# Two post-norm transformer layers with mixed attention and gated feed-forward

A Trainium2 kernel in raw Bass, and a series of changes to it. Each change is traced through the code, then its result is given.

The kernel streams the weights of two layers in chunks, all but the first through `raw`, and splits each chunk into a high part `whi` on the scalar engine and a low part `wlo` on the vector engine, so that PE can form products from three passes. Layer 0 runs the A and B heads and layer 1 the sixteen C heads; `norm` adds the residual, normalises the rows and, except the last time, hands them to PE for transposing, and a gated feed-forward follows each attention. In layer 1, PE interleaves projection work with four rounds of two head pairs over 22 slots: scores, then softmax on the scalar and vector engines, then transposes, then values gathered in `bank[3]`. The eight PSUM banks are reused from stage to stage. Counting semaphores such as `scores_done`, `pnorm_ready`, `probT_ready`, `pv_done`, `oThi_ready` and `oTlo_ready` order the engines.

## The inputs

The reference program's inputs, by name, type and shape:

~~~text
x: float32 [1, 256, 1024]
even_w_in: float32 [1, 1024, 2500]
even_kv_norm: float32 [1, 128]
even_w_uk: float32 [1, 8, 64, 128]
even_w_uv: float32 [1, 8, 128, 64]
even_w_out: float32 [1, 1024, 1024]
odd_w_in: float32 [1, 1024, 3072]
odd_w_out: float32 [1, 1024, 1024]
ln_mix_g: float32 [2, 1024]
ln_mix_b: float32 [2, 1024]
ffn_gate: float32 [2, 1024, 2816]
ffn_up: float32 [2, 1024, 2816]
ffn_down: float32 [2, 2816, 1024]
ln_ffn_g: float32 [2, 1024]
ln_ffn_b: float32 [2, 1024]
~~~

## The kernel

This version passes the check below. Parts that the changes do not touch are left out, as marked.

~~~python
from contextlib import ExitStack
import concourse.bass as bass
from concourse import mybir
F32 = mybir.dt.float32
F32R = mybir.dt.float32r
ALU = mybir.AluOpType
ACT = mybir.ActivationFunctionType
AX_X = mybir.AxisListType.X
P = 128
D = 1024
S = 256
KT = D // P
DH = 64
A_HEADS, B_HEADS, C_HEADS, I_HEADS = 8, 8, 16, 4
GH = 4
TOPK = min(256, S // 4)
DFF = -(-8 * D // (3 * 256)) * 256
FT = DFF // P
PAIRS = FT // 2
ALPHA = (2 * 2) ** 0.25
LN_EPS, RMS_EPS = 1e-5, 1e-6
CW = 2048
HW = CW // 2
RING, RAW = 6, 2
AHEAD = 4
L0_IN, L0_OUT, L0_FFN = 0, 10, 14
ORDER = (0, 1, 4, 5, 6, 2, 7, 8, 3, 9, 12, 10, 13, 11)
# ... lines 28 to 33 left out
CHUNKS = L1_FFN + 3 * PAIRS
NORM_CHUNK = (L0_OUT + 3, L1_IN - 1, L1_OUT + 3, CHUNKS - 1)
NEG = -1e30
MASKED = -1e38
TAKEN = -3e38
TRI = 3 * P
def build(nc, x, xT, stream, w_uk, w_uv, kv_norm, ln_rows, consts, out):
    with ExitStack() as ctx:
        def sb(name, shape, dt=F32):
            return ctx.enter_context(nc.sbuf_tensor(name, shape, dt))
        def sem(name):
            return ctx.enter_context(nc.semaphore(name))
# ... lines 46 to 70 left out
        bank = [ctx.enter_context(nc.psum_tensor(f"bank{b}", [P, 512], F32)) for b in range(8)]
# ... lines 72 to 83 left out
        FIRST = [slice(i * CW // 2, (i + 1) * CW // 2) for i in range(2)]
        QUARTER = [slice(i * CW // 4, (i + 1) * CW // 4) for i in range(4)]
# ... lines 86 to 89 left out
        idx = scratch[:, 4, :]
        wq_i = small[:, 64:72].rearrange("p (t i) -> p t i", t=2)
        m8 = small[:, 72:88].rearrange("p (t e) -> p t e", t=2)
        nmax = small[:, 0:8].rearrange("p (b t) -> p b t", b=4)
        rsum = small[:, 8:16].rearrange("p (b t) -> p b t", b=4)
        rinv = small[:, 16:24].rearrange("p (b t) -> p b t", b=4)
        stats = small[:, 128:152].rearrange("p (t c) -> p t c", t=2)
        mv = small[:, 152:156].rearrange("p (t c) -> p t c", t=2)
        lnv = small[:, 156:158]
        rstd = small[:, 158:160]
        msq = small[:, 160:162]
        eps = small[:, 162:164]
        raw_loaded = [[sem(f"raw_loaded{i}{j}") for j in range(2)] for i in range(RAW)]
# ... lines 103 to 141 left out
        Z_AT, R_AT, BV_AT = {0: 0, 5: 1, 8: 2, 11: 3}, {2: 0, 7: 1, 10: 2, 13: 3}, {5: 0, 10: 1, 12: 2, 15: 3}
        S_AT, T_AT, AV_AT = {5: 0, 8: 1, 11: 2, 13: 3}, {8: 0, 11: 1, 13: 2, 15: 3}, {10: 0, 12: 1, 15: 2, 16: 3}
        EARLY = (0, 5, 11)
        BOTH_AT = (10, 12)
        SLOTS1 = 22
        FILL1 = [(4 + s // 2, s % 2) for s in range(SLOTS1)]
        C_START = (0, 5, 10, 15)
        CS_AT = {u: r for r, u in enumerate(C_START)}
        CL_AT = {u + e: 2 * r + e for r, u in enumerate(C_START) for e in range(2)}
        CT_AT = {u + 4: r for r, u in enumerate(C_START)}
        CV_AT = {u + 5: r for r, u in enumerate(C_START)}
        A_PAIRS, B_PAIRS, C_PAIRS = A_HEADS // 2, B_HEADS // 2, C_HEADS // 2
        PV = {}
        for s in range(SLOTS0):
            for kind, at in (("B", BV_AT), ("A", AV_AT)):
                if s in at:
                    PV[kind, at[s]] = len(PV)
        for j in range(C_PAIRS):
            PV["C", j] = len(PV)
        SOFT_PV = [PV["A", j] for j in range(A_PAIRS)] + [PV["C", j] for j in range(C_PAIRS)]
        LOOPS = (PAIRS - 3) // 2
        WARM = 11
        FF_SLOT = [t % 4 for t in range(FT - 2)] + [4, 5]
        TR_BANK = (4, 0, 4)
        def o_place(kind, j):
            if kind == "C":
                return bank[3], j % 2, j
            if kind == "A":
                return (bank[6], 0, j) if j < 2 else (bank[3], j - 2, j)
            return bank[1 if j == 3 else 6], 1, 4 + j
        def both_kts(s):
            return slice(AV_AT[s], 5 + BV_AT[s], 4 + BV_AT[s] - AV_AT[s])
        def probT_bank(n):
            return bank[(3, 0, 1, 2)[n % 4]] if n >= A_HEADS else bank[2 * (n % 2)] if n >= A_HEADS - 2 else bank[7 - n % 2]
        def score_bank(n):
            return bank[(0, 1, 6, 7)[n % 4]] if n >= A_HEADS else bank[2 + n % 2]
        def turned_pair(n, t, b):
            return bank[TR_BANK[n] + 2 * t + b // 2][:, b % 2 * S:(b % 2 + 1) * S].rearrange("p (k s) -> p k s", k=2)
        def rows_bank(t):
            return bank[t][:].rearrange("p (j g f) -> p j g f", j=2, g=2)
        def tile_bank(t):
            return 2 * ((t + 1) % 2)
        @block.sync
        def _(sp):
            half = (slice(0, HW), slice(HW, CW))
            sp.dma_start(first[:, FIRST[0]], stream[0][:, FIRST[0]]).then_inc(first_loaded[0], 16)
            for j in range(2):
                sp.dma_start(hT[:, 4 * j:4 * j + 4], xT[:, 4 * j:4 * j + 4]).then_inc(xT_loaded[j], 16)
            sp.dma_start(first[:, FIRST[1]], stream[0][:, FIRST[1]]).then_inc(first_loaded[1], 16)
            for c in range(1, L0_FFN):
                for j in range(2):
                    if c > RAW:
                        sp.wait_ge(wlo_ready, 2 * (c - RAW) + j - 1)
                    sp.dma_start(raw[:, c % RAW, half[j]], stream[ORDER[c]][:, half[j]]
                                 ).then_inc(raw_loaded[c % RAW][j], 16)
            def pairs_of_chunks(first, end):
                with sp.Fori(first // RAW, end // RAW) as i:
                    for s in range(RAW):
# ... lines 200 to 204 left out
            for c in range(L1_IN - 1, L1_OUT + 1):
                for j in range(2):
                    sp.wait_ge(wlo_ready, 2 * (c - RAW) + j - 1)
                    at = L1_IN + L1_ORDER[c - L1_IN] if L1_IN <= c < L1_OUT else c
                    sp.dma_start(raw[:, c % RAW, half[j]], stream[at][:, half[j]]).then_inc(raw_loaded[c % RAW][j], 16)
            pairs_of_chunks(L1_OUT + 1, CHUNKS)
            for t in range(2):
# ... lines 212 to 231 left out
            def zero_future(t, done, n, ready):
                blocks = t.rearrange("p (b c) -> p b c", b=3)[:, 0:3:2, :]
                pool.wait_ge(done, n)
                nc.gpsimd.affine_select(out=blocks, in_=blocks, pattern=[[0, 2], [1, P]], compare_op=ALU.is_gt,
                                        fill=0.0, base=0, channel_multiplier=-1).then_inc(ready, 1)
# ... lines 237 to 261 left out
        def _(act):
            def split_hi_half(c, j, i=0):
                act.wait_ge(raw_loaded[c % RAW][j], 16 * (c // RAW + c % RAW) + 16 * (RING // RAW) * i)
                nc.scalar.copy(whi[:, c % RING, j * HW:(j + 1) * HW], raw[:, c % RAW, j * HW:(j + 1) * HW]
                               ).then_inc(whi_ready, 1)
            def split_hi(c, i=0):
                if c >= RING or not isinstance(i, int):
                    act.wait_ge(chunk_used, c - RING + 1 + RING * i)
                for j in range(2):
                    split_hi_half(c, j, i)
            def evac_proj(c, n, dst, scale=1.0):
                act.wait_ge(chunk_used, c + 1)
                nc.scalar.activation(dst, bank[4 + n % 2][:].rearrange("p (t c) -> p t c", t=2), ACT.Copy,
                                     scale=scale).then_inc(proj_evac, 1)
            def exp_rows(n):
                act.wait_ge(max_done, 2 * n + 2)
                p = prob[:, n % 4]
                if n >= 4:
                    act.wait_ge(rinv_ready, n // 2 - 1)
                nc.scalar.activation(p[:, 0:P], p[:, 0:P], ACT.Exp, bias=nmax[:, n % 4, 0:1],
                                     accum_out=rsum[:, n % 4, 0:1])
                nc.scalar.activation(p[:, P:TRI], p[:, P:TRI], ACT.Exp, bias=nmax[:, n % 4, 1:2],
                                     accum_out=rsum[:, n % 4, 1:2]).then_inc(probs_ready, 1)
            def evac_probT(n):
                act.wait_ge(probT_done, n + 1)
                if n >= 4:
                    act.wait_ge(pv_done, SOFT_PV[(n - 4) // 2] + 1)
                nc.scalar.copy(probT[:, n % 4], probT_bank(n)[:, 0:TRI]).then_inc(probT_ready, 1)
            def evac_oT_hi(kind, j):
                o, half, kt = o_place(kind, j)
                act.wait_ge(pv_done, PV[kind, j] + 1)
                nc.scalar.copy(oThi[:, kt, :], o[:, half * S:(half + 1) * S]).then_inc(oThi_ready, 1)
            def evac_both_hi(s):
                act.wait_ge(pv_done, PV["A", AV_AT[s]] + 1)
                nc.scalar.copy(oThi[:, both_kts(s), :], bank[6][:].rearrange("p (k s) -> p k s", k=2)
                               ).then_inc(oThi_ready, 2)
            def evac_moba_hi(r):
                act.wait_ge(pv_done, PV["C", 2 * r + 1] + 1)
                nc.scalar.copy(oThi[:, 2 * r:2 * r + 2, :], bank[3][:].rearrange("p (k s) -> p k s", k=2)
                               ).then_inc(oThi_ready, 2)
            def norm_rstd(n, t):
                k = 2 * n + t
                act.wait_ge(mv_ready, k + 1)
                nc.scalar.activation(lnv[:, t:t + 1], mv[:, t, 1:2], ACT.Ln, bias=eps[:, 0:1]).then_inc(lnv_ready, 1)
                act.wait_ge(lnv_ready, k + 1)
                nc.scalar.activation(rstd[:, t:t + 1], lnv[:, t:t + 1], ACT.Exp, scale=-0.5).then_inc(rstd_ready, 1)
            def norm(n):
                norm_rstd(n, 0)
                if n == 1:
                    split_hi(NORM_CHUNK[n] + AHEAD - 1)
                for b in range(4):
                    part = (slice(None), slice(2 * b, 2 * b + 2), slice(0, P))
                    turned = turned_pair(n, 0, b)
                    act.wait_ge(tr0_done, 2 * n + b // 2 + 1)
                    nc.scalar.copy(hThi[part], turned).then_inc(hThi0_ready, 1)
                    nc.scalar.copy(hT[part], turned).then_inc(hT0_ready, 1)
                norm_rstd(n, 1)
                split_hi(NORM_CHUNK[n] + AHEAD)
                for b in range(4):
                    act.wait_ge(tr1_done, 2 * n + b // 2 + 1)
                    nc.scalar.copy(hThi[:, 2 * b:2 * b + 2, P:S], turned_pair(n, 1, b)).then_inc(hThi_ready, 1)
            act.preload_act_table_set("natural_log_exp_and_others")
            def first_quarter(i):
                act.wait_ge(first_loaded[i // 2], 16)
                nc.scalar.copy(whi[:, 0, QUARTER[i]], first[:, QUARTER[i]]).then_inc(first_hi, 1)
            first_quarter(0)
            first_quarter(1)
            for b in range(4):
                act.wait_ge(xT_loaded[b // 2], 16)
                nc.scalar.copy(hThi[:, 2 * b:2 * b + 2], hT[:, 2 * b:2 * b + 2]).then_inc(hThi_ready, 1)
            first_quarter(2)
            first_quarter(3)
            split_hi(1)
            split_hi_half(2, 0)
            act.wait_ge(chunk_used, 1)
            nc.scalar.copy(crawT, bank[4][:, S:2 * S])
            nc.scalar.copy(wT, bank[4][DH:DH + I_HEADS, 0:S])
            nc.scalar.copy(kiT[0:DH], bank[4][0:DH, 0:S])
            nc.scalar.copy(kiT[DH:P], bank[4][0:DH, 0:S]).then_inc(proj_evac, 1)
            split_hi_half(2, 1)
            split_hi_half(3, 0)
# ... lines 343 to 354 left out
                nc.scalar.activation(scratch[:, i, :], bank[i][:, 0:TRI], ACT.Relu, scale=DH ** -0.5
                                     ).then_inc(relu_done, 1)
            act.wait_ge(msq_ready, 2)
            nc.scalar.activation(lnv, msq, ACT.Ln, bias=eps[:, 1:2], scale=1.0 / P).then_inc(clnv_ready, 1)
            act.wait_ge(clnv_ready, 1)
            nc.scalar.activation(rstd, lnv, ACT.Exp, scale=-0.5).then_inc(crstd_ready, 1)
            split_hi(4)
            evac_proj(2, 2, qT[:, 0:2, :], DH ** -0.5)
            split_hi(5)
            act.wait_ge(ukT_done, 1)
            nc.scalar.copy(ukT, bank[6][:]).then_inc(ukT_ready, 1)
            act.wait_ge(ctr_done, 1)
            nc.scalar.copy(cT, bank[7][:, S:2 * S]).then_inc(cT_ready, 1)
            evac_proj(3, 3, kT[:, 0:2, :])
            act.wait_ge(kA_done, 1)
            for j in range(2):
                nc.scalar.copy(kT[:, 4 + 2 * j:6 + 2 * j, :], bank[6 + j][:].rearrange("p (k s) -> p k s", k=2)
# ... lines 372 to 382 left out
            def fill_split_hi(c, half):
                if half == 0:
                    act.wait_ge(chunk_used, c - RING + 1)
                split_hi_half(c, half)
            def stick_chain(m):
# ... lines 388 to 399 left out
            def stick_exp(m):
                for n in (2 * m, 2 * m + 1):
                    act.wait_ge(rem_done, n + 1)
                    if n >= 2:
                        act.wait_ge(pv_done, PV["B", m - 1] + 1)
                    nc.scalar.activation(stick[:, n % 2, :], bank[n % 2][:, 0:TRI], ACT.Exp).then_inc(a_exp, 1)
            def dsa_exp(j):
                exp_rows(2 * j)
                exp_rows(2 * j + 1)
# ... lines 409 to 470 left out
            def ffn(L):
                base = L0_FFN if L == 0 else L1_FFN
                ffn_rows(L, base)
                for t in (2, 3):
                    ffn_tile(L, base + t, t)
                with act.Fori(0, LOOPS) as i:
                    for j in range(2):
                        c = base + 4 + 3 * j
                        split_hi(c + AHEAD, i)
                        ffn_tile(L, c + 1, 4 + 2 * j, i)
                        ffn_tile(L, c + 2, 5 + 2 * j, i)
                c = base + 4 + RING * LOOPS
                for at in range(3):
                    more = c + at + AHEAD < CHUNKS
                    if at < 2:
                        ffn_tile(L, c + at, 4 + 4 * LOOPS + at, 0, more, at == 1)
                    elif more:
                        split_hi(c + at + AHEAD)
# ... lines 489 to 494 left out
            def evac_l1(q):
                what, g = L1_WHAT[q]
                dst = {"q": qT[:, 2 * g:2 * g + 2, :], "k": kT[:, 2 * g:2 * g + 2, :], "v": v[:, :, g * S:(g + 1) * S]}
                if q == 2:
                    act.wait_ge(norm_ready, 8)
                evac_proj(L1_IN + q, 10 + q, dst[what], DH ** -0.5 if what == "q" else 1.0)
            for q in range(4):
                split_hi(L1_IN + q + AHEAD)
                if q < 2:
                    if q == 0:
                        act.wait_ge(rows_done, 2)
                    else:
                        act.wait_ge(chunk_used, L1_IN + 2)
                    nc.scalar.copy(v[:, q, 0:2 * S], bank[4 + q][:]).then_inc(proj_evac, 1)
                else:
                    evac_l1(q)
            for s in range(SLOTS1):
                q, half = FILL1[s]
                if half == 0 and 4 < q <= 12:
                    evac_l1(q - 1)
                if s in CV_AT:
                    evac_moba_hi(CV_AT[s])
                if s in CT_AT:
                    for n in range(4 * CT_AT[s], 4 * CT_AT[s] + 4):
                        evac_probT(A_HEADS + n)
                fill_split_hi(L1_IN + q + AHEAD, half)
                if s in CL_AT:
                    exp_rows(A_HEADS + 2 * CL_AT[s])
                    exp_rows(A_HEADS + 2 * CL_AT[s] + 1)
            norm(2)
            act.preload_act_table_set("silu_and_others")
            ffn(1)
            act.preload_act_table_set("natural_log_exp_and_others")
            norm_rstd(3, 0)
            norm_rstd(3, 1)
        @block.vector
        def _(dve):
            def split_lo_half(c, j, i=0):
                cols = slice(j * HW, (j + 1) * HW)
                dve.wait_ge(whi_ready, 2 * c + j - 1 + 2 * RING * i)
                nc.vector.tensor_tensor(wlo[:, c % RING, cols], raw[:, c % RAW, cols],
                                        whi[:, c % RING, cols].bitcast(F32), ALU.subtract).then_inc(wlo_ready, 1)
            def split_lo(c, i=0):
                for j in range(2):
                    split_lo_half(c, j, i)
            def logits(n, slope, table):
                dve.wait_ge(scores_done, n + 1)
                if n >= 4:
                    dve.wait_ge(probT_done, n - 3)
                p = prob[:, n % 4]
                nc.vector.scalar_tensor_tensor(out=p, in0=table, scalar=float(slope), in1=score_bank(n)[:, 0:TRI],
                                               op0=ALU.mult, op1=ALU.add).then_inc(logits_done, 1)
                dve.wait_ge(logits_done, n + 1)
                nc.vector.tensor_reduce(nmax[:, n % 4, 0:1], p[:, 0:P], AX_X, ALU.max, negate=True
                                        ).then_inc(max_done, 1)
                nc.vector.tensor_reduce(nmax[:, n % 4, 1:2], p[:, P:TRI], AX_X, ALU.max, negate=True
                                        ).then_inc(max_done, 1)
            def normalise(j):
                b = slice(2 * (j % 2), 2 * (j % 2) + 2)
                dve.wait_ge(probs_ready, 2 * j + 2)
                if j >= 2:
                    dve.wait_ge(pnorm_ready, 2 * j - 2)
                nc.vector.reciprocal(rinv[:, b], rsum[:, b]).then_inc(rinv_ready, 1)
                dve.wait_ge(rinv_ready, j + 1)
                for n in (2 * j, 2 * j + 1):
                    p = prob[:, n % 4]
                    nc.vector.tensor_scalar(p[:, 0:P], p[:, 0:P], rinv[:, n % 4, 0:1], None, ALU.mult)
                    nc.vector.tensor_scalar(p[:, P:TRI], p[:, P:TRI], rinv[:, n % 4, 1:2], None, ALU.mult
                                            ).then_inc(pnorm_ready, 1)
            def evac_oT_lo(kind, j):
                o, half, kt = o_place(kind, j)
                dve.wait_ge(oThi_ready, PV[kind, j] + 1)
                nc.vector.tensor_tensor(oTlo[:, kt, :], o[:, half * S:(half + 1) * S], oThi[:, kt, :].bitcast(F32),
                                        ALU.subtract).then_inc(oTlo_ready, 1)
            def evac_both_lo(s):
                dve.wait_ge(oThi_ready, PV["A", AV_AT[s]] + 1)
                nc.vector.tensor_tensor(oTlo[:, both_kts(s), :], bank[6][:].rearrange("p (k s) -> p k s", k=2),
                                        oThi[:, both_kts(s), :].bitcast(F32), ALU.subtract).then_inc(oTlo_ready, 2)
            def evac_moba_lo(r):
                pairs = slice(2 * r, 2 * r + 2)
                dve.wait_ge(oThi_ready, PV["C", 2 * r + 1] + 1)
                nc.vector.tensor_tensor(oTlo[:, pairs, :], bank[3][:].rearrange("p (k s) -> p k s", k=2),
                                        oThi[:, pairs, :].bitcast(F32), ALU.subtract).then_inc(oTlo_ready, 2)
            def norm(n):
                last = n == 3
                if n == 0:
                    dve.wait_ge(x_loaded, 16)
                for t in range(2):
                    k = 2 * n + t
                    for a in range(2):
                        hh = h[:, t, a * 512:(a + 1) * 512]
                        if t and a:
                            dve.wait_ge(chunk_used, NORM_CHUNK[n] + 1)
                        else:
                            dve.wait_ge(acc_done, 3 * n + 2 * t + a + 1)
                        nc.vector.scalar_tensor_tensor(out=hh, in0=hh, scalar=ALPHA, in1=bank[4 + 2 * t + a][:],
                                                       op0=ALU.mult, op1=ALU.add).then_inc(res_done, 1)
                        dve.wait_ge(res_done, 2 * k + a + 1)
                        nc.vector.bn_stats(stats[:, t, 6 * a:6 * a + 6], hh).then_inc(stat_done, 1)
                        if n == 1 and t == 1 and a == 0:
                            split_lo_half(NORM_CHUNK[n] + AHEAD - 1, 0)
                    dve.wait_ge(stat_done, 2 * k + 2)
                    nc.vector.bn_aggr(mv[:, t], stats[:, t]).then_inc(mv_ready, 1)
                    dve.wait_ge(mv_ready, k + 1)
                    dve.wait_ge(rows_loaded, 32 * (n + 1))
                    for a in range(2):
                        cols = slice(a * 512, (a + 1) * 512)
                        nc.vector.scalar_tensor_tensor(out=h[:, t, cols], in0=h[:, t, cols], scalar=mv[:, t, 0:1],
                                                       in1=grow[:, cols], op0=ALU.subtract, op1=ALU.mult
                                                       ).then_inc(scaled, 1)
                    dve.wait_ge(rstd_ready, k + 1)
                    for a in range(2):
                        cols = slice(a * 512, (a + 1) * 512)
                        dve.wait_ge(scaled, 2 * k + a + 1)
                        nc.vector.scalar_tensor_tensor(out=h[:, t, cols], in0=h[:, t, cols],
                                                       scalar=rstd[:, t:t + 1], in1=brow[:, cols], op0=ALU.mult,
                                                       op1=ALU.add).then_inc(norm_ready, 1)
                if n == 1:
                    split_lo_half(NORM_CHUNK[n] + AHEAD - 1, 1)
                if last:
                    return
                for b in range(4):
                    part = (slice(None), slice(2 * b, 2 * b + 2), slice(P, S))
                    dve.wait_ge(hThi_ready, 4 * (n + 1) + 2 * (b // 2) + 2)
                    nc.vector.tensor_tensor(hTlo[part], turned_pair(n, 1, b), hThi[part].bitcast(F32), ALU.subtract
                                            ).then_inc(hTlo_ready, 1)
                split_lo(NORM_CHUNK[n] + AHEAD)
            def first_quarter(i):
                dve.wait_ge(first_hi, i + 1)
                nc.vector.tensor_tensor(wlo[:, 0, QUARTER[i]], first[:, QUARTER[i]],
                                        whi[:, 0, QUARTER[i]].bitcast(F32), ALU.subtract).then_inc(first_lo, 1)
            first_quarter(0)
            for b in range(4):
# ... lines 628 to 732 left out
            def ffn_tile(L, c, t, i=0, more=1, alo_first=False):
# ... lines 734 to 749 left out
                nc.vector.tensor_tensor(alo[:, FF_SLOT[t], :], aful[:, t % 2], ahi[:, FF_SLOT[t], :].bitcast(F32),
                                        ALU.subtract).then_inc(alo_ready, 1)
                if more and alo_first:
                    split_lo(c + AHEAD, i)
            def ffn(L):
                base = L0_FFN if L == 0 else L1_FFN
                ffn_rows(L, base)
                for t in (2, 3):
                    ffn_tile(L, base + t, t)
                with dve.Fori(0, LOOPS) as i:
                    for j in range(2):
                        c = base + 4 + 3 * j
                        split_lo(c + AHEAD, i)
                        ffn_tile(L, c + 1, 4 + 2 * j, i)
                        ffn_tile(L, c + 2, 5 + 2 * j, i)
                c = base + 4 + RING * LOOPS
                for at in range(3):
                    more = c + at + AHEAD < CHUNKS
                    if at < 2:
                        ffn_tile(L, c + at, 4 + 4 * LOOPS + at, 0, more, at == 1)
                    elif more:
                        split_lo(c + at + AHEAD)
            split_lo(NORM_CHUNK[0] + AHEAD - 1)
            norm(0)
            ffn(0)
            norm(1)
            for q in range(4):
                split_lo(L1_IN + q + AHEAD)
            for s in range(SLOTS1):
                q, half = FILL1[s]
                if s in CV_AT:
                    evac_moba_lo(CV_AT[s])
                if s - 1 in CL_AT:
                    normalise(A_PAIRS + CL_AT[s - 1])
                if s in CL_AT:
                    for hd in (2 * CL_AT[s], 2 * CL_AT[s] + 1):
                        logits(A_HEADS + hd, 2.0 ** (-8.0 * (hd + 1) / C_HEADS), dcaus)
                split_lo_half(L1_IN + q + AHEAD, half)
            norm(2)
            ffn(1)
            norm(3)
        @block.tensor
        def _(pe):
            mm = nc.tensor.matmul
            HT_PASSES = ((whi, hThi), (whi, hTlo), (wlo, hThi))
            AT_PASSES = ((whi, ahi), (whi, alo), (wlo, ahi))
            def chunk(c, i=0):
                pe.wait_ge(wlo_ready, 2 * c + 2 * RING * i)
            def cols_out(dst, slot, off, first=False):
                for k in range(KT):
                    if first and k % 2 == 0:
# ... lines 801 to 804 left out
                return last
            def halves_out(dst, slot, off):
                for k in range(KT):
                    mm(dst[:], whi[:, slot, off + k * P:off + (k + 1) * P],
# ... lines 809 to 812 left out
                return last
            def rows_out(dst, slot, t, n=0):
                def products(k, hi):
                    for j, (w, a) in enumerate(HT_PASSES):
# ... lines 817 to 849 left out
            def proj_quarter(c, n, half, part, is_v):
                if half == 0 and part == 0:
                    chunk(c)
                    if n >= 2:
                        pe.wait_ge(proj_evac, n - 1)
                dst = bank[4 + n % 2][:, half * S:(half + 1) * S]
                for k in range(part * 4, part * 4 + 4):
# ... lines 857 to 862 left out
                if half == 1 and part == 1:
                    last.then_inc(chunk_used, 1)
            def proj_half(c, n, half, is_v):
                if half == 0:
                    chunk(c)
                    if n >= 2:
                        pe.wait_ge(proj_evac, n - 1)
                dst = bank[4 + n % 2][:, half * S:(half + 1) * S]
                if is_v:
# ... lines 872 to 874 left out
                if half == 1:
                    last.then_inc(chunk_used, 1)
            def out_part(c, kts, t, a, start=False, stop=False):
                for j in range(2):
                    for q, (w, o) in enumerate(AT_PASSES):
                        last = mm(bank[4 + 2 * t + a][:], o[:, kts[j], t * P:(t + 1) * P],
                                  w[:, c % RING, j * D + a * 512:j * D + (a + 1) * 512],
                                  start=(start and q == 0 and j == 0), stop=(stop and q == 2 and j == 1),
                                  skip_group_check=True)
                return last
            def out_chunk(c, kts, start=False):
                for t in range(2):
                    for a in range(2):
                        last = out_part(c, kts, t, a, start)
                last.then_inc(chunk_used, 1)
            def last_out(parts, n, rest=None):
                for c, kts, alos in parts:
                    chunk(c)
                    if alos:
                        pe.wait_ge(alo_ready, alos)
                    end = c == parts[-1][0]
                    for a in range(2):
                        last = out_part(c, kts, 0, a, stop=end)
                        if end:
                            last.then_inc(acc_done, 1)
                for a in range(2):
                    if a == 1 and rest:
                        out_part(*rest, 1, 1).then_inc(chunk_used, 1)
                    for c, kts, _ in parts:
                        last = out_part(c, kts, 1, a, stop=(c == parts[-1][0]))
                        if a == 1:
                            last.then_inc(chunk_used, 1)
                    if a == 0:
                        last.then_inc(acc_done, 1)
            def transpose_probs(n):
                pe.wait_ge(pnorm_ready, n + 1)
                if n >= A_HEADS:
                    if n % 4 == 0 and n > A_HEADS:
                        pe.wait_ge(oTlo_ready, PV["C", (n - A_HEADS) // 2])
                elif n % 2 == 0:
                    pe.wait_ge(probT_ready, n)
                    if n == A_HEADS - 2:
                        pe.wait_ge(a_exp, B_HEADS)
                elif n < A_HEADS - 2:
                    pe.wait_ge(oTlo_ready, n)
                for b in range(3):
                    last = nc.tensor.transpose(probT_bank(n)[:, b * P:(b + 1) * P], prob[:, n % 4, b * P:(b + 1) * P],
                                               ident)
                last.then_inc(probT_done, 1)
            def score_pair(j, q_at, k_at):
                for t in range(2):
                    for e in range(2):
                        rows = slice(DH * e, DH * e + DH)
                        last = mm(score_bank(2 * j + e)[:, t * P:t * P + (t + 1) * P],
                                  qT[rows, q_at, t * P:(t + 1) * P], kT[rows, k_at, 0:(t + 1) * P],
                                  start=True, stop=True)
                        if t == 1:
                            last.then_inc(scores_done, 1)
            def value_pair(kind, j, v_at, a):
                o, half, _ = o_place(kind, j)
                for e in range(2):
                    rows = o[DH * e:DH * e + DH, half * S:(half + 1) * S]
                    mm(rows, v[:, 0, v_at + e * DH:v_at + (e + 1) * DH], a[e][:, 0:S], start=True, stop=False)
                for e in range(2):
                    rows = o[DH * e:DH * e + DH, half * S:(half + 1) * S]
                    last = mm(rows[:, P:S], v[:, 1, v_at + e * DH:v_at + (e + 1) * DH], a[e][:, S:TRI],
                              start=False, stop=True)
                last.then_inc(pv_done, 1)
            def dots(j):
                for t in range(2):
# ... lines 945 to 1007 left out
            def stick_scores(m):
# ... lines 1009 to 1015 left out
                for e in range(2):
                    rows = slice(DH * e, DH * e + DH)
                    mm(bank[e][:, S:TRI], kT[rows, m, P:S], qT[rows, m, P:S], start=False, stop=False,
                       skip_group_check=True).then_inc(z_done, 1)
            def stick_rest(m):
                for n in (2 * m, 2 * m + 1):
# ... lines 1022 to 1027 left out
            def stick_values(m):
                pe.wait_ge(proj_evac, 10 if m >= 2 else 5)
                pe.wait_ge(a_masked, 2 * m + 2)
                if m:
                    pe.wait_ge(oTlo_ready, PV["B", m])
                    if m < 3:
                        pe.wait_ge(probT_ready, 2 * m)
                else:
                    pe.wait_ge(kA_ready, 2)
                value_pair("B", m, m * P, (stick[:, 0], stick[:, 1]))
            def dsa_values(j):
                pe.wait_ge(vA_ready, 2)
                pe.wait_ge(probT_ready, 2 * j + 2)
                if j < 2:
                    pe.wait_ge(oTlo_ready, PV["A", j] - 1)
                elif j == 2:
                    pe.wait_ge(logits_done, A_HEADS)
                else:
                    pe.wait_ge(oTlo_ready, PV["A", 3])
                value_pair("A", j, 512 + j * P, (probT[:, 2 * j % 4], probT[:, (2 * j + 1) % 4]))
            def moba_values(j):
                pe.wait_ge(proj_evac, 10 + (2 if j < 4 else L1_WHAT.index(("v", j // 2)) + 1))
                pe.wait_ge(probT_ready, A_HEADS + 2 * j + 2)
                pe.wait_ge(oTlo_ready, PV["C", j - j % 2])
                n = A_HEADS + 2 * j
                value_pair("C", j, j * P, (probT[:, n % 4], probT[:, (n + 1) % 4]))
            L0_KTS = {10: ((4, 5), ("B", 1)), 11: ((0, 1), ("A", 1)), 12: ((6, 7), ("B", 3)), 13: ((2, 3), ("A", 3))}
            def fill_l0(c, half, part):
                if c < L0_OUT:
                    proj_quarter(c, c, half, part, c in (4, 9))
                    return
                kts, pair = L0_KTS[c]
                if part == 0:
                    if half == 0:
                        chunk(c)
                        pe.wait_ge(oTlo_ready, PV[pair] + 1)
                        if c == 10:
                            pe.wait_ge(proj_evac, L0_OUT - 1)
                    elif c == 10:
                        pe.wait_ge(oTlo_ready, PV["A", 1] + 1)
                        pe.wait_ge(probT_ready, A_HEADS - 2)
                elif c == 10 and half == 0:
                    pe.wait_ge(proj_evac, L0_OUT)
                if (c, half, part) != (12, 1, 1):
                    last = out_part(c, kts, half, part, c == 10)
                    if half == 1 and part == 1:
                        last.then_inc(chunk_used, 1)
            def visit_l0(s):
                if s in T_AT:
# ... lines 1077 to 1114 left out
            def turn_rows(L, tile):
                pe.wait_ge(amul_ready, FT * L + 2)
                for t in range(2):
                    last = nc.tensor.transpose(bank[4 + tile][:, t * P:(t + 1) * P],
                                               aful[:, tile, t * P:(t + 1) * P], ident)
                last.then_inc(ff_turned, 1)
# ... lines 1121 to 1126 left out
            def down(L, c, p, i=0, start=False):
                chunk(c, i)
                pe.wait_ge(alo_ready, FT * L + 2 * p + 2 + 4 * i)
                out_chunk(c, (2 * p % 4, 2 * p % 4 + 1), start)
            def ffn(L, n):
                base = L0_FFN if L == 0 else L1_FFN
                norm_transposes(n, 0)
                chunk(base + 1)
                two = slice(base % RING, base % RING + 2)
                rows_wide(2 * L + 1, 0, two, bank[0][:]).then_inc(rows_done, 1)
                norm_transposes(n, 1)
                rows_wide(2 * L + 1, 1, two, bank[1][:]).then_inc(chunk_used, 2)
                def four_tiles(i, first=False):
                    for j in range(2):
                        c = base + 4 + 3 * j
                        down(L, c, j, i, first and j == 0)
                        gate_up(L, c + 1, 4 + 2 * j, i)
                        gate_up(L, c + 2, 5 + 2 * j, i)
                chunk(base + 2)
                halves_out(bank[tile_bank(2)], (base + 2) % RING, 0).then_inc(gate_done, 1)
                turn_rows(L, 0)
                turn_rows(L, 1)
                halves_out(bank[tile_bank(2) + 1], (base + 2) % RING, KT * P).then_inc(chunk_used, 1)
                chunk(base + 3)
                halves_out(bank[tile_bank(3)], (base + 3) % RING, 0).then_inc(gate_done, 1)
                halves_out(bank[tile_bank(3) + 1], (base + 3) % RING, KT * P).then_inc(chunk_used, 1)
                four_tiles(0, first=True)
                with pe.Fori(1, LOOPS) as i:
                    four_tiles(i)
                c, p = base + 4 + RING * LOOPS, 2 * LOOPS
                gate_up(L, c, 2 * p + 4)
                gate_up(L, c + 1, 2 * p + 5)
                last_out([(c + 2 + j, FF_SLOT[2 * (p + j):2 * (p + j) + 2], FT * L + 2 * (p + j) + 2)
                          for j in range(3)], n + 1)
            ffn(0, 0)
            norm_transposes(1, 0)
            chunk(L1_IN + 1)
            pe.wait_ge(proj_evac, 10)
            both = slice((L1_IN + 1) % RING, L1_IN % RING + 1, RING - 1)
            rows_wide(2, 0, both, bank[4][:]).then_inc(rows_done, 1)
            norm_transposes(1, 1)
            rows_wide(2, 1, both, bank[5][:]).then_inc(chunk_used, 2)
            for q in (2, 3):
                for half in range(2):
                    proj_half(L1_IN + q, 10 + q, half, False)
            def fill_l1(q, half, part):
                c = L1_IN + q
                if q < 12:
                    proj_quarter(c, 10 + q, half, part, L1_WHAT[q][0] == "v")
                    return
                q -= 12
                if part == 0:
                    if half == 0:
                        chunk(c)
                        pe.wait_ge(oTlo_ready, PV["C", 2 * q + 1] + 1)
                        if q == 0:
                            pe.wait_ge(proj_evac, 21)
                    elif q == 0:
                        pe.wait_ge(logits_done, A_HEADS + C_HEADS)
                elif q == 0 and half == 0:
                    pe.wait_ge(proj_evac, 22)
                if (q, half, part) != (2, 1, 1):
                    last = out_part(c, (2 * q, 2 * q + 1), half, part, q == 0)
                    if half == 1 and part == 1:
                        last.then_inc(chunk_used, 1)
            def moba_scores(r):
                pe.wait_ge(proj_evac, 10 + L1_WHAT.index(("k", r)) + 1)
                for j in (2 * r, 2 * r + 1):
                    if r:
                        pe.wait_ge(logits_done, A_HEADS + 2 * j - 2)
                        pe.wait_ge(probT_ready, A_HEADS + 4 * r)
                    score_pair(A_PAIRS + j, j, j)
            for s in range(SLOTS1):
                if s in CV_AT:
                    moba_values(2 * CV_AT[s])
                    moba_values(2 * CV_AT[s] + 1)
                if s in CS_AT and s:
                    moba_scores(CS_AT[s])
                if s in CT_AT:
                    for n in range(4 * CT_AT[s], 4 * CT_AT[s] + 4):
                        transpose_probs(A_HEADS + n)
                fill_l1(*FILL1[s], 0)
                if s == 0:
                    moba_scores(0)
                fill_l1(*FILL1[s], 1)
            pe.wait_ge(oTlo_ready, A_PAIRS + B_PAIRS + C_PAIRS)
            last_out(((L1_OUT + 3, (6, 7), 0),), 2, rest=(L1_OUT + 2, (4, 5)))
            ffn(1, 2)
def _blocks(w, cols):
    return w[:, cols].reshape(KT, P, -1).transpose(1, 0, 2)
def _tiles(w, start, n):
    import numpy as np
    return np.stack([_blocks(w, slice(start + P * j, start + P * (j + 1))) for j in range(n)], 1)
def _rows(w, kt):
    return w[kt * P:(kt + 2) * P].reshape(2, P, -1).transpose(1, 0, 2)
def weight_stream(w_in0, w_out0, w_in1, w_out1, gate, up, down):
# ... lines 1223 to 1225 left out
    chunks = []
    def add(*parts):
        chunks.append(np.concatenate([p.reshape(P, -1) for p in parts], 1))
    keys = np.concatenate([w_in0[:, ki:ki + DH + I_HEADS], w_in0[:, ki:ki + DH - I_HEADS]], 1)
# ... lines 1230 to 1237 left out
    def out_rows(w):
        for q in range(4):
            add(_rows(w, 2 * q))
    def ffn(L):
        def gu(t):
            add(_tiles(gate[L], t * P, 1), _tiles(up[L], t * P, 1))
        for t in range(2):
            cols = slice(t * P, (t + 1) * P)
            add(np.concatenate([_blocks(gate[L], cols), _blocks(up[L], cols)], 2))
        for p in range(1, PAIRS):
            gu(2 * p)
            gu(2 * p + 1)
            if p < PAIRS - 2:
                add(_rows(down[L], 2 * (p - 1)))
        for p in range(PAIRS - 3, PAIRS):
            add(_rows(down[L], 2 * p))
# ... lines 1254 to 1273 left out
def kernel(**inputs):
# ... lines 1275 to 1294 left out
    for k in arrays:
        arrays[k] = np.ascontiguousarray(arrays[k])
        ap[k] = nc.dram_tensor(k, arrays[k].shape, mybir.dt.from_np(arrays[k].dtype), kind="ExternalInput").ap()
    out = nc.dram_tensor("out_0", (2, P, D), F32, kind="ExternalOutput").ap()
# ... lines 1299 to 1304 left out
~~~

## The check

Each version is built for the chip and then run in the instruction-level simulator with its race detector on. The run must end, and the outputs must be finite and agree with the reference within bounds. A version can fail by a data race (a PSUM bank conflict among them), a semaphore race, a deadlock, NaN or inf, wrong values, a read of memory that it has not written, or a refusal by the build. The simulator fills memory that was never written with NaN and refuses most reads of bytes that still belong to an earlier tile.

## Change 1, to the kernel above

~~~diff
--- before.py
+++ after.py
@@ -909,8 +909,7 @@
             def transpose_probs(n):
                 pe.wait_ge(pnorm_ready, n + 1)
                 if n >= A_HEADS:
-                    if n % 4 == 0 and n > A_HEADS:
-                        pe.wait_ge(oTlo_ready, PV["C", (n - A_HEADS) // 2])
+                    pe.wait_ge(probT_ready, n)
                 elif n % 2 == 0:
                     pe.wait_ge(probT_ready, n)
                     if n == A_HEADS - 2:
~~~

For heads at or above `A_HEADS`, `transpose_probs` now waits for `probT_ready` to reach `n` before every transpose, in place of the `oTlo_ready` wait on every fourth head. Two things are to be checked: whether `evac_moba_lo` has finished reading `bank[3]` before a later round's transpose writes it, and whether `evac_probT` of head `n - 1` can complete without anything PE issues after that wait.

`o_place` puts both pairs of a round in `bank[3]`, and `probT_bank` sends heads 12, 16 and 20 there too. For head 12, PE first passes `pe.wait_ge(pnorm_ready, n + 1)`, here 13. That count comes from `normalise(6)`, which the vector loop runs in slot 6. `evac_moba_lo(0)` stands in slot 5 of the same loop, behind its wait for the scalar engine's read. The Trainium skill's PSUM page calls VectorE's queue strict FIFO, so both reads lie before count 13. Heads 16 and 20 follow in the same way, with slots 10 and 11, then 15 and 16.

`evac_probT(n - 1)` needs `probT_done` at n, raised by the previous head's transposes, which PE issues before the wait. It also needs `pv_done`: layer 0 counts for heads 8 to 11, then 9 for heads 12 and 13 and 10 for heads 14 and 15, raised in slot 5, ahead of slot 9. Before it in slot 4 the scalar loop runs `evac_l1(5)`, whose chunk PE finishes in slot 3; in slot 14 `evac_l1(10)` needs a chunk finished in slot 13. Nothing behind the wait is needed.

Verdict: it passes the check.

Result: the version passed the check.

## Change 2, to the kernel above

~~~diff
--- before.py
+++ after.py
@@ -93,7 +93,7 @@
         nmax = small[:, 0:8].rearrange("p (b t) -> p b t", b=4)
         rsum = small[:, 8:16].rearrange("p (b t) -> p b t", b=4)
         rinv = small[:, 16:24].rearrange("p (b t) -> p b t", b=4)
-        stats = small[:, 128:152].rearrange("p (t c) -> p t c", t=2)
+        stats = small[:, 104:140].rearrange("p (t c) -> p t c", t=2)
         mv = small[:, 152:156].rearrange("p (t c) -> p t c", t=2)
         lnv = small[:, 156:158]
         rstd = small[:, 158:160]
@@ -882,6 +882,15 @@
                                   start=(start and q == 0 and j == 0), stop=(stop and q == 2 and j == 1),
                                   skip_group_check=True)
                 return last
+            def out_half(c, kts, half, first, end):
+                dst = (bank[7], bank[2])[half][:, 0:S]
+                for j in range(2):
+                    for q, (w, o) in enumerate(AT_PASSES):
+                        at = j * D + 512 + half * S
+                        last = mm(dst, o[:, kts[j], P:S], w[:, c % RING, at:at + S],
+                                  start=(half == 1 and first and q == 0 and j == 0), stop=(end and q == 2 and j == 1),
+                                  skip_group_check=True)
+                return last
             def out_chunk(c, kts, start=False):
                 for t in range(2):
                     for a in range(2):
@@ -898,6 +907,15 @@
                         if end:
                             last.then_inc(acc_done, 1)
                 for a in range(2):
+                    if a == 1 and n == 3:
+                        for half in range(2):
+                            for c, kts, _ in parts:
+                                last = out_half(c, kts, half, c == parts[0][0], c == parts[-1][0])
+                                if half == 1:
+                                    last.then_inc(chunk_used, 1)
+                            if half == 0:
+                                last.then_inc(acc_done, 1)
+                        break
                     if a == 1 and rest:
                         out_part(*rest, 1, 1).then_inc(chunk_used, 1)
                     for c, kts, _ in parts:
~~~

`stats` moves to a wider range of `small`, and `last_out` with `n == 3` computes the last 512 columns of row tile 1 as two halves through the new `out_half`, into `bank[7]` and `bank[2]`. Two things are to be checked: whether every column of `stats[:, t]` that `bn_aggr` reads has been written by `bn_stats`, and whether `norm(3)` adds the sums placed in `bank[2]` to those in `bank[7]`.

`stats` now spans 36 columns of `small`, split by `t=2` into 18 per row tile. In `norm` the line `nc.vector.bn_stats(stats[:, t, 6 * a:6 * a + 6], hh)` runs for `a` = 0 and 1 and fills columns 0 to 11. `nc.vector.bn_aggr(mv[:, t], stats[:, t])` takes all 18, and its wait on `stat_done` for `2 * k + 2` covers only the two calls. With `t` = 0 that means `small` columns 104 to 115 are written and 104 to 121 are read. Columns 116 to 121 belong to a third group that no `bn_stats` call fills, so the first aggregate of `norm(0)` reads unwritten memory.

`out_half` sends weight columns 512 to 767 to `bank[7]` and 768 to 1023 to `bank[2]`. For `t` = 1 and `a` = 1, `norm(3)` adds `bank[4 + 2 * t + a]`, which is `bank[7]` alone. The last 256 columns of that tile therefore lose three chunks of the down projection. This second fault would give wrong values, but `norm(0)` runs before `ffn(1)`, so the unwritten read is met first.

Verdict: it reads memory that it has not written, or goes out of bounds.

Result: the version read memory that it had not written, or went out of bounds.

~~~text
RuntimeError: Attempt to read data for sbuf tensor small (id: 21) accessed memory that's partially uninitialized
~~~

## Change 3, to the kernel above

~~~diff
--- before.py
+++ after.py
@@ -172,9 +172,9 @@
         def both_kts(s):
             return slice(AV_AT[s], 5 + BV_AT[s], 4 + BV_AT[s] - AV_AT[s])
         def probT_bank(n):
-            return bank[(3, 0, 1, 2)[n % 4]] if n >= A_HEADS else bank[2 * (n % 2)] if n >= A_HEADS - 2 else bank[7 - n % 2]
+            return bank[2] if n >= A_HEADS else bank[2 * (n % 2)] if n >= A_HEADS - 2 else bank[7 - n % 2]
         def score_bank(n):
-            return bank[(0, 1, 6, 7)[n % 4]] if n >= A_HEADS else bank[2 + n % 2]
+            return bank[n % 2] if n >= A_HEADS else bank[2 + n % 2]
         def turned_pair(n, t, b):
             return bank[TR_BANK[n] + 2 * t + b // 2][:, b % 2 * S:(b % 2 + 1) * S].rearrange("p (k s) -> p k s", k=2)
         def rows_bank(t):
~~~

For heads at or above `A_HEADS`, `probT_bank` now always returns `bank[2]`, and `score_bank` alternates between `bank[0]` and `bank[1]`; no wait is changed. Two things are to be checked: whether `evac_probT` has read `bank[2]` before the next head's transposes overwrite it, and whether `logits` has read `bank[0]` and `bank[1]` before the second pair of a `moba_scores` round overwrites them.

`transpose_probs` handles heads 8 to 11 in slot 4. Its waits there are `pe.wait_ge(pnorm_ready, n + 1)` and, only past head 8 with `n % 4 == 0`, one on `oTlo_ready`. `normalise(4)` and `normalise(5)` bring `pnorm_ready` to 12 in slots 1 and 2. None of these counts follows `evac_probT`'s read, so head 9's transposes can enter `bank[2]` while head 8's are still being copied out.

`moba_scores(0)` runs in slot 0 for `j` = 0 and 1, and its waits on `logits_done` and `probT_ready` stand under `if r:`. Heads 8 and 9 go to `bank[0]` and `bank[1]`, and heads 10 and 11 now go to the same two. PE raises `scores_done` to 9 for head 8 and proceeds to the second pair with no wait on the vector engine. `logits(8)` asks for that 9 and reads `bank[0]` with head 10's matmuls unordered against it. The Trainium skill's PSUM page names a PE write beside a VectorE read of one bank and quadrant a collision. Slot 0 precedes slot 4, so this fault is met first.

Verdict: it fails with a data race.

Result: the version failed with a data race.

~~~text
PsumBankConflict: PSUM bank conflict (core 0): DVE READ(bank0) and the earlier PE WRITE(bank0) both use PSUM bank 0, partitions 0-31, and nothing orders them: the earlier instruction is PE instruction #1874 and engine DVE is only synchronized with PE instructions through #1870. Two engines may not access one 2048-byte PSUM bank within the same 32-partition quadrant at the same time, reads included and whether or not their bytes overlap (here partitions 0-127 on PE and 0-127 on DVE): the bank is one single-ported RAM per partition and the hardware does not arbitrate. On trn2 the NEFF runs to completion and NRT reports TRAINIUM_NC_ERROR_TYPE_PSUM_COLLISION (NRT_EXEC_COMPLETED_WITH_ERR, code 1004), a colliding read can return corrupted data and a colliding Activation or DVE write is mostly dropped; measured for every pairing of a PE write, an Activation read or write and a DVE read or write in one block, clean across quadrants and across banks. Order the two with a semaphore wait, or put them on different banks. (neuron-cc's scheduler fences such pairs, in a pass concourse does not run; Tile serializes the accesses to each PSUM bank.)
[cut]
~~~

## Change 4, on top of change 1

~~~diff
--- before.py
+++ after.py
@@ -172,7 +172,7 @@
         def both_kts(s):
             return slice(AV_AT[s], 5 + BV_AT[s], 4 + BV_AT[s] - AV_AT[s])
         def probT_bank(n):
-            return bank[(3, 0, 1, 2)[n % 4]] if n >= A_HEADS else bank[2 * (n % 2)] if n >= A_HEADS - 2 else bank[7 - n % 2]
+            return bank[n % 4] if n >= A_HEADS else bank[2 * (n % 2)] if n >= A_HEADS - 2 else bank[7 - n % 2]
         def score_bank(n):
             return bank[(0, 1, 6, 7)[n % 4]] if n >= A_HEADS else bank[2 + n % 2]
         def turned_pair(n, t, b):
@@ -909,7 +909,8 @@
             def transpose_probs(n):
                 pe.wait_ge(pnorm_ready, n + 1)
                 if n >= A_HEADS:
-                    pe.wait_ge(probT_ready, n)
+                    if n % 4 == 3 and n > A_HEADS + 3:
+                        pe.wait_ge(oTlo_ready, PV["C", (n - A_HEADS) // 2 - 1])
                 elif n % 2 == 0:
                     pe.wait_ge(probT_ready, n)
                     if n == A_HEADS - 2:
@@ -1193,7 +1194,7 @@
                 for j in (2 * r, 2 * r + 1):
                     if r:
                         pe.wait_ge(logits_done, A_HEADS + 2 * j - 2)
-                        pe.wait_ge(probT_ready, A_HEADS + 4 * r)
+                        pe.wait_ge(probT_ready, A_HEADS + 2 * j - 2)
                     score_pair(A_PAIRS + j, j, j)
             for s in range(SLOTS1):
                 if s in CV_AT:
~~~

For the layer 1 heads, `probT_bank` becomes `bank[n % 4]`, `transpose_probs` waits on `oTlo_ready` only at each later round's fourth head, and the `probT_ready` wait in `moba_scores` becomes per pair. Two things are to be checked: whether scores enter `bank[0]` and `bank[1]` only after `evac_probT` has read them, and whether `moba_values` writes `bank[3]` only after `evac_probT` has read the transposes there.

Heads 8 to 11 now have their transposes in `bank[0]`, `bank[1]`, `bank[2]` and `bank[3]`. In slot 5 the scores of pair 2 enter `bank[0]` and `bank[1]`, after `pe.wait_ge(probT_ready, A_HEADS + 2 * j - 2)`, which is 10 for `j` = 2. `evac_probT` raises the count by one per head, so 10 means that heads 8 and 9 have been read from exactly those two banks. Pair 3 goes to `bank[6]` and `bank[7]`. The score banks hold.

`o_place("C", 0)` is `bank[3]`, half 0, so `moba_values(0)` writes its columns 0 to 255. It runs first in slot 5, before the scores. Besides `proj_evac`, its counts are `probT_ready` at `A_HEADS + 2 * j + 2`, again 10, and `oTlo_ready` at `PV["C", 0]`, which is 8 and belongs to layer 0. `bank[3]` now holds head 11, whose `evac_probT` raises `probT_ready` only to 12. The scalar engine can still be reading head 11, or waiting its turn behind head 10, when PE's first value matmul writes the same bank. No semaphore orders the two, so the write races with the read.

Verdict: it fails with a data race.

Result: the version failed with a data race.

~~~text
PsumBankConflict: PSUM bank conflict (core 0): PE WRITE(bank3) and the earlier Activation READ(bank3) both use PSUM bank 3, partitions 0-31, and nothing orders them: the earlier instruction is Activation instruction #342 and engine PE is only synchronized with Activation instructions through #340. Two engines may not access one 2048-byte PSUM bank within the same 32-partition quadrant at the same time, reads included and whether or not their bytes overlap (here partitions 0-127 on Activation and 0-63 on PE): the bank is one single-ported RAM per partition and the hardware does not arbitrate. On trn2 the NEFF runs to completion and NRT reports TRAINIUM_NC_ERROR_TYPE_PSUM_COLLISION (NRT_EXEC_COMPLETED_WITH_ERR, code 1004), a colliding read can return corrupted data and a colliding Activation or DVE write is mostly dropped; measured for every pairing of a PE write, an Activation read or write and a DVE read or write in one block, clean across quadrants and across banks. Order the two with a semaphore wait, or put them on different banks. (neuron-cc's scheduler fences such pairs, in a pass concourse does not run; Tile serializes the accesses to each PSUM bank.)
[cut]
~~~

## Change 5, on top of change 1

~~~diff
--- before.py
+++ after.py
@@ -1047,7 +1047,7 @@
             def moba_values(j):
                 pe.wait_ge(proj_evac, 10 + (2 if j < 4 else L1_WHAT.index(("v", j // 2)) + 1))
                 pe.wait_ge(probT_ready, A_HEADS + 2 * j + 2)
-                pe.wait_ge(oTlo_ready, PV["C", j - j % 2])
+                pe.wait_ge(oTlo_ready, PV["C", j])
                 n = A_HEADS + 2 * j
                 value_pair("C", j, j * P, (probT[:, n % 4], probT[:, (n + 1) % 4]))
             L0_KTS = {10: ((4, 5), ("B", 1)), 11: ((0, 1), ("A", 1)), 12: ((6, 7), ("B", 3)), 13: ((2, 3), ("A", 3))}
~~~

`moba_values` now waits for `oTlo_ready` to reach `PV["C", j]` for every pair, where it waited for the count belonging to the even pair of the round. Two things are to be checked: whether `value_pair` for `j` leaves intact any result in `bank[3]` that is still to be read, and whether `oTlo_ready` can reach `PV["C", j]` for odd `j` before that pair's `pv_done`.

`o_place` gives pair `j` the half `j % 2` of `bank[3]`: columns 0 to 255 for even pairs, 256 to 511 for odd ones. While pair 0 is unread, `value_pair` for `j` = 1 writes only the other half; by the Trainium skill's PSUM page its `start=True` clears status bits in the bank, not data. For even `j` the expression `PV["C", j]` equals the former count, 8 + `j`, so every earlier pair has been subtracted before its half is reused. No result is lost.

In slot 5 `moba_values(0)` passes with `oTlo_ready` at 8, the layer 0 total, and raises `pv_done` to 9. `moba_values(1)` now asks for `oTlo_ready` at 9. The next increment is `evac_moba_lo(0)`, which adds 2 in one step and first waits for `oThi_ready` at `PV["C", 2 * r + 1] + 1`, which is 10. That count stands at 8; `evac_moba_hi(0)` adds 2 and waits for `pv_done` at 10. The tenth increment is the last matmul of pair 1, behind PE's own wait. PE, the vector engine and the scalar engine wait in a circle.

Verdict: it deadlocks.

Result: the version deadlocked.

~~~text
DeadlockException: Deadlock detected!
simulate(): machine quiescent with 21 timeline(s) still parked — deadlock:
  Core 0: ACT waits for PE, PE waits for DVE, DVE waits for ACT.
  The program has branches, so an instruction said to be still to come may never run.
  Core 0: ACT is stuck at I-964 (EventSemaphore, just before kernel.py:300): pv_done (Sem153) is 9 and must be >= 10. PE I-4343 (Matmult, kernel.py:939) would add 1, but comes 3 instructions after I-4340, where PE is stuck; 6 more instructions would add to it.
  Core 0: PE is stuck at I-4340 (Matmult, kernel.py:936): oTlo_ready (Sem157) is 8 and must be >= 9. DVE I-1983 (TensorTensor, kernel.py:576) would add 2, but comes 1 instruction after I-1982, where DVE is stuck; 3 more instructions would add to it.
[cut]
~~~
